# A change to a kernel

A Trainium2 kernel in raw Bass. Each change is traced through the code before it is run; then its result is given, and at the end why.

## The inputs

From the reference program:

~~~python
D_MODEL = 1024
BATCH = 1
SEQ = 256
DEPTH = 2
CHUNK = 64
Q_BLOCK = 128
RMS_EPS = 1e-6
FOX_HEADS = 4
FOX_HEAD_DIM = 64
DSA_HEADS = 4
DSA_HEAD_DIM = 64
DSA_KV_RANK = 128
IDX_HEADS = 8
IDX_HEAD_DIM = 32
IDX_TOPK = 256
RWKV_HEADS = 8
RWKV_HEAD_DIM = 64
RWKV_W_LORA = 64
RWKV_A_LORA = 64
RWKV_V_LORA = 32
RWKV_G_LORA = 128
RWKV_LN_EPS = 64e-5
FOX_W = FOX_HEADS * FOX_HEAD_DIM
DSA_W = DSA_HEADS * DSA_HEAD_DIM
RWKV_W = RWKV_HEADS * RWKV_HEAD_DIM
N_BRANCH = 3
GATE_W = N_BRANCH * D_MODEL
D_FF_DENSE = 2816
N_EXPERTS = 8
TOP_K_EXPERTS = 2
D_FF_EXPERT = 3584
FOX_COLS = (FOX_W, FOX_W, FOX_W, FOX_HEADS)
DSA_COLS = (DSA_W, DSA_KV_RANK, IDX_HEADS * IDX_HEAD_DIM, IDX_HEAD_DIM, IDX_HEADS)
RWKV_COLS = (RWKV_W, RWKV_W, RWKV_W, RWKV_W_LORA, RWKV_A_LORA, RWKV_G_LORA)
FOX_IN = sum(FOX_COLS)
DSA_IN = sum(DSA_COLS)
RWKV_IN = sum(RWKV_COLS)
D_IN = FOX_IN + DSA_IN + RWKV_IN + GATE_W
kernel_name = "hybrid_fox_dsa_rwkv7_moe_trunk"
~~~

The reference program's inputs, by name, type and shape:

~~~text
x: float32 [1, 256, 1024]
w_in: float32 [2, 1024, 6316]
b_gate: float32 [2, 3072]
g_mix: float32 [2, 1024]
fox_f_bias: float32 [2, 4]
dsa_kv_norm: float32 [2, 128]
dsa_w_uk: float32 [2, 4, 64, 128]
dsa_w_uv: float32 [2, 4, 128, 64]
rwkv_mu: float32 [2, 1792]
rwkv_w0: float32 [2, 512]
rwkv_w_up: float32 [2, 64, 512]
rwkv_a0: float32 [2, 512]
rwkv_a_up: float32 [2, 64, 512]
rwkv_g_up: float32 [2, 128, 512]
rwkv_k_k: float32 [2, 512]
rwkv_k_a: float32 [2, 512]
rwkv_r_k: float32 [2, 8, 64]
rwkv_ln_g: float32 [2, 512]
rwkv_ln_b: float32 [2, 512]
vres_down: float32 [1, 1024, 32]
vres_mu: float32 [1, 32]
vres_up: float32 [1, 32, 512]
vres_v0: float32 [1, 512]
p_fox: float32 [2, 256, 1024]
p_dsa: float32 [2, 256, 1024]
p_rwkv: float32 [2, 512, 1024]
w_out: float32 [2, 1024, 1024]
g_ffn: float32 [2, 1024]
ffn_w_gate: float32 [1, 1024, 2816]
ffn_w_up: float32 [1, 1024, 2816]
ffn_w_down: float32 [1, 2816, 1024]
router_w: float32 [1, 1024, 8]
router_b: float32 [1, 8]
moe_w_gate: float32 [1, 8, 1024, 3584]
moe_w_up: float32 [1, 8, 1024, 3584]
moe_w_down: float32 [1, 8, 3584, 1024]
g_final: float32 [1024]
~~~

## The kernel

This version passes the check below. Parts that the changes do not touch are left out, as marked.

~~~python
from contextlib import ExitStack
import concourse.bass as bass
from concourse import mybir
F32 = mybir.dt.float32
I32 = mybir.dt.int32
ALU = mybir.AluOpType
ACT = mybir.ActivationFunctionType
AX = mybir.AxisListType.X
PE_ENGINE = mybir.EngineType.PE
P = 128
D = 1024
KD = D // P
T = 256
NT = T // P
# ... lines 15 to 31 left out
NE = 8
# ... lines 33 to 36 left out
DECAY = 0.6065306597126334
# ... lines 38 to 42 left out
GROUPS = (NG, SCAP // 32)
NSLOT = sum(GROUPS)
NMAIN = NE // 2
HALVES = ((0, 512), (2048, 384))
# ... lines 47 to 52 left out
def trunk(nc, a, out):
    ctx = ExitStack()
    with ctx:
        base = (nc.sbuf_base + 63) // 64 * 64
        end = nc.sbuf_usable_end
        cursor = [base]
        def place(name, shape, at=None, dt=F32):
            n = 4
            for s in shape[1:]:
                n *= s
            if at is None:
                at = cursor[0]
                cursor[0] = (at + n + 31) // 32 * 32
            assert at + n <= end, (name, at + n, end)
            return nc.alloc_sbuf_tensor_at(name, shape, dt, offset=at)
# ... lines 68 to 77 left out
        ident = place("ident", [P, P])
        ones = place("ones", [P, P])
# ... lines 80 to 85 left out
        id32 = place("id32", [P, 32])
# ... lines 87 to 98 left out
        cst = place("cst", [P, 8])
        junk = place("junk", [P, 1])
        tokr = place("tokr", [P, NT])
# ... lines 102 to 104 left out
        rs = place("rs", [P, T])
        VA = place("VA", [P, P])
# ... lines 107 to 116 left out
        w_uk = place("w_uk", [P, DEPTH, 2, KV])
        w_uv = place("w_uv", [P, DEPTH, DH, HD])
# ... lines 119 to 124 stand in the diff
        h = place("h", [P, KD, T])
        grow = place("grow", [P, D], h0)
# ... lines 127 to 129 left out
        NS, NSE = 3, 8
# ... lines 131 to 137 left out
        nsq2 = place("nsq2", [P, KD, T], r1 + 16384)
# ... lines 139 to 144 left out
        rsb = place("rsb", [P, T], r1 + 93248)
        u34 = place("u34", [P, 512], r1 + 86016)
# ... lines 147 to 169 left out
        rq = rb + 16384
# ... lines 171 to 197 left out
        fz, ft, F8, nF8, cc, ccs, cn, ct, iq, ik, iw = (A3[n] for n in (
            "fz", "ft", "F8", "nF8", "cc", "ccs", "cn", "ct", "iq", "ik", "iw"))
        sc, wk, eq, cs, m8, cnt, st, crin = (A3[n] for n in (
# ... lines 201 to 203 left out
        nsqs = [place("nsq0", [P, KD, T], r1 + 32768), place("nsq1", [P, KD, T], moe0)]
# ... lines 205 to 210 left out
        ht = place("ht", [P, NT, D], mask0)
# ... lines 212 to 223 left out
        (SpT, Sl, Sp, lg, mr, sl, eqr, nr, gt, ex, pos) = (E[n] for n in (
            "SpT", "Sl", "Sp", "lg", "mr", "sl", "eqr", "nr", "gt", "ex", "pos"))
# ... lines 226 to 228 left out
        (tot, ekey, rank, small, place2, over, extra, cb, first, capx, count) = (E[n] for n in (
            "tot", "ekey", "rank", "small", "place2", "over", "extra", "cb", "first", "capx", "count"))
# ... lines 231 to 233 left out
        aT = [place(f"aT{g}", [P, 16, 32], at) for g, at in enumerate(
            (h0 + 4 * KD * 384, h0 + 4 * KD * 384 + 2048, moe0 + 4 * KD * 384))]
        banks = [ctx.enter_context(nc.psum_tensor(f"bank{i}", [P, 512], F32)) for i in range(8)]
        def sem(name):
            return ctx.enter_context(nc.semaphore(name))
        S = {n: sem(n) for n in (
            "consts", "rows_in", "gmix_in", "gmix", "tok_std", "tok_inv", "diag", "x_in", "smallw_in", "vecs", "sq_ready", "std_ready", "h_ready",
            "x_ready", "squares", "added", "fox_z", "fox_e", "fox_l", "fox_F", "max_ready", "exp_ready", "p_ready",
            "css", "cstd", "cn_ready", "sel_ready", "shift_ready", "k_ready", "tanh_ready", "masks", "amasks", "w_zero",
# ... lines 243 to 249 stand in the diff
            "ys_act", "ys_dve", "xg_full", "xg_done", "spt_full", "spt_done", "s_full", "x_done")}
        slot_full = [sem(f"slot_full{i}") for i in range(NSE)]
# ... lines 252 to 254 left out
        def need(eng, name, value):
            assert value > 0
            eng.wait_ge(S[name], value)
        def stepper(eng, name):
            n = [0]
            def step(ins):
                ins.then_inc(S[name], 1)
                n[0] += 1
# ... lines 263 to 268 left out
        filling = {}
        ring = [8]
        def open_bank(pe, name, b=None):
            if b is None:
                b = turn[0] % ring[0]
                turn[0] += 1
            if fills[b]:
                pe.wait_ge(bank_done[b], fills[b])
            fills[b] += 1
            filling[name] = (b, fills[b])
            return banks[b]
        def close_bank(ins, name):
            ins.then_inc(bank_full[filling[name][0]], 1)
        def take(eng, name):
            b, n = filling[name]
            eng.wait_ge(bank_full[b], n)
            return banks[b]
        def done(ins, name):
            ins.then_inc(bank_done[filling[name][0]], 1)
        def need_sb(eng, name):
            b, n = filling[name]
            eng.wait_ge(bank_done[b], n)
# ... lines 291 to 293 left out
        def open_slot(pe, name):
# ... lines 295 to 298 left out
            pe.wait_ge(slot_full[s], 16 * loads[s])
# ... lines 300 to 343 left out
        QUADS = ((1, 1), (0, 0), (1, 0), (0, 1))
# ... lines 345 to 348 left out
        def _(pe):
# ... lines 350 to 355 left out
            for tt, g in XPARTS:
                n = f"x{tt}{g}"
                b = v4(open_bank(pe, n))
                for j in range(4):
                    k = 4 * g + j
                    ins = nc.tensor.transpose(b[:, j, :], xt[:, tt, k * P:(k + 1) * P], ident[:, :])
                close_bank(ins, n)
            def vectors():
                need(pe, "rows_in", 16 * 14)
# ... lines 365 to 399 stand in the diff
                    ins = mm(o, w[:, k, c:c + n], rhs[:, k, :], start=k == 0, stop=k == nk - 1)
# ... lines 401 to 407 left out
            def probs_t(nm):
# ... lines 409 to 411 left out
                for hh in range(4):
                    ins = nc.tensor.transpose(b[:, hh, :], L0[:, hh, :], ident[:, :])
                close_bank(ins, n)
                need(pe, "p_ready", 2 * (2 * l + (nm == "d")) + 2)
                for kb in range(2):
                    n = f"{l}{nm}t{1 + kb}"
                    b = v4(open_bank(pe, n))
                    for hh in range(4):
                        ins = nc.tensor.transpose(b[:, hh, :], L1b[:, hh, kb * P:(kb + 1) * P], ident[:, :])
# ... lines 421 to 427 stand in the diff
                pair(L + "fk", w, 256)
# ... lines 429 to 627 left out
                for tt in range(NT):
                    b = v4(open_bank(pe, f"{l}vt{tt}"))
                    for j in range(4):
                        src = (mx[:, 8 + j] if l else vf[:, j])[:, tt * P:(tt + 1) * P]
# ... lines 632 to 708 left out
                        if n == 15:
                            close_bank(ins, f"{l}xl{q}")
# ... lines 711 to 717 stand in the diff
                    nm, src, off, g, j = fill.pop(0)
                    n = f"{l}{nm}{g}"
                    if nm == "pd" and g == 0 and j == 0:
                        pe.wait_ge(slot_full[load_at[L + "pa"][0]], 16 * load_at[L + "pa"][1])
# ... lines 722 to 749 left out
                for c in range(NC):
# ... lines 751 to 770 left out
                    if c < NC - 1:
# ... lines 772 to 778 left out
                        for j in range(4):
                            for u in range(2):
                                ins = mm(bz[hs(u), j * HD:(j + 1) * HD], bt[hs(q), tt, head(u, j)],
                                         SA[hs(q), tt, col(u, j)], start=False, stop=j == 3,
                                         skip_group_check=True)
# ... lines 784 to 843 left out
                            ins = mm(b[:, j, :], w[:, k, m * P:(m + 1) * P], yT[:, k, :], start=k == 0, stop=k == 3)
                    close_bank(ins, n)
# ... lines 846 to 877 stand in the diff
                        n = f"{l}xo{2 * s + g}"
                        b = v2(open_bank(pe, n))
                        for j in range(2):
                            for k in range(KD):
                                if s == 0 and g == 0 and j == 0 and k % 2 == 0:
                                    pe.wait_ge(S["merged"], 4 * l + k // 2 + 1)
                                ins = mm(b[:, j, :], w[:, k, 256 * g + P * j:256 * g + P * j + P], sq[:, k, :],
# ... lines 885 to 906 stand in the diff
                        if n % 4:
                            si = (loop_fill["d"][1] + n % 4 - 1) % NS
                            loads[si] += 1
                            dense_at[n] = (slots[si], slot_full[si], 16 * loads[si])
# ... lines 911 to 914 left out
                    def weights(n):
# ... lines 916 to 924 stand in the diff
                    def bank7(n, j):
                        w = 512 if MATS[n][1] < NCH - 1 else 256
                        b = open_bank(pe, f"dm{n}b{j}", 4 * (n % 2) + j)
                        return b[:, 0:w].rearrange("p (u r t) -> p u r t", u=2, t=P)
                    def plain(n, between=None):
                        a11, a12, _, _ = quarters(weights(n), n)
# ... lines 931 to 934 left out
                        block_of(o[:, 0], a11, lambda k: t[:, k, 0:P])
# ... lines 936 to 942 stand in the diff
                        o3 = bank7(n, 3)
                        pe.wait_ge(S["mix_ready"], 4 * n + 4)
                        pe.wait_ge(S["h_ready"], KD + 4)
                        block_of(o3[:, 1], s4, lambda k: h[:, 4 + k, P:T])
                        pe.wait_ge(S["hd_ready"], 2)
                        o2 = bank7(n, 2)
                        block_of(o2[:, 1], s1, lambda k: h[:, k, P:T])
                        close_bank(block_of(o2[:, 0], s3, lambda k: hd[:, 1, k, :]), f"dm{n}b2")
# ... lines 951 to 954 left out
                    def mixed(n):
# ... lines 956 to 961 left out
                        close_bank(block_of(o1[:, 0], s2, lambda k: hd[:, 0, k, :]), f"dm{n}b1")
                        o2 = bank7(n, 2)
                        block_of(o2[:, 1], s1, lambda k: h[:, k, P:T])
                        close_bank(block_of(o2[:, 0], s3, lambda k: hd[:, 1, k, :]), f"dm{n}b2")
                        pe.wait_ge(S["mix_ready"], 4 * n + 4)
                        ins = block_of(o3[:, 1], s4, lambda k: h[:, 4 + k, P:T])
                        close_bank(ins, f"dm{n}b3")
# ... lines 969 to 975 stand in the diff
                        if n > 1:
# ... lines 977 to 979 left out
                    for n in range(NGU, len(MATS)):
                        c = MATS[n][1]
                        a11, a12, _, a22 = quarters(weights(n), n)
# ... lines 983 to 986 left out
                        def product(i, w, rhs):
# ... lines 988 to 993 left out
                            for r in range(4):
                                for k in range(x_):
                                    ins = mm(v4(banks[i])[:, r, :], w[:, k, r * P:r * P + P], rhs[:, k, :],
                                             start=new and r == 0 and k == 0, stop=final and r == 3 and k == x_ - 1,
                                             skip_group_check=True)
# ... lines 999 to 1016 left out
                    for n in range(NGU):
                        dense_free[n] = (bank_full[filling[f"dm{n}b3"][0]], filling[f"dm{n}b3"][1])
                    for n in range(NGU, len(MATS) - 1):
                        dense_free[n] = (S["dense_used"], n - NGU + 1)
                    dense_free[len(MATS) - 1] = (bank_full[6], filling["da6"][1])
                    while turn[0] % 8 != 7:
# ... lines 1023 to 1040 stand in the diff
                turn[0] += 1
            loop_fill["e"] = (list(fills), list(loads))
# ... lines 1043 to 1069 left out
            def item(s, i, j, last=False, hint=False, first=False):
                ng, ahead, marked = GROUPS[s], GROUPS[1 - s], None
                half_at = (2 * NG * s, 2 * NG * s + ng)
                def slot(n):
                    if first:
                        room, full, count = early(2 * i + s, n)
                        pe.wait_ge(full, count)
                        return room
                    si, r = later_at(n), n // NSE
                    pe.wait_ge(slot_full[si], i * 96 + 16 * (loads[si] + early_loads[si] + 3 * s - 6 + r + 1))
                    return slots[si]
                def added(n):
# ... lines 1082 to 1188 left out
            last = GROUPS[-1]
# ... lines 1190 to 1200 left out
        def _(sp):
            def vec(tile, row, ap):
                n = ap.shape[0]
                sp.dma_start(rows[row:row + n, tile, :], ap).then_inc(S["rows_in"], 16)
            def lk(ap):
                return ap.rearrange("l (k p) -> (l k) p", p=P)
            sp.dma_start(xt[:, :, :], a["x"][0].rearrange("(t p) d -> p t d", p=P)).then_inc(S["x_in"], 16)
            sp.dma_start(rows[0:16, 0, :], lk(a["g_mix"])).then_inc(S["gmix_in"], 16)
            def load(name, width, views):
                s, n = load_at[name]
                if (s, n - 1) in before:
                    sm, v = before[(s, n - 1)]
                    sp.wait_ge(sm, v)
                for i, (dst, src) in enumerate(views(slots[s])):
                    assert i == 0
                    sp.dma_start(dst, src).then_inc(slot_full[s], 16)
            before = {load_at[n]: released[n] for n in released}
            def columns(l, c0, n):
                src = w_in[l].rearrange("(k p) n -> p k n", p=P)[:, :, c0:c0 + n]
# ... lines 1220 to 1239 left out
            for l in range(DEPTH):
                L = f"{l}"
                load(L + "w0", 512, columns(l, FOX0, 512))
                if l == 0:
# ... lines 1244 to 1256 left out
                    sp.dma_start(b_rt[:, :], a["router_b"].broadcast_to([P, NE])).then_inc(S["rows_in"], 16)
                s, n = load_at[L + "w1"]
                if (s, n - 1) in before:
                    sm, v = before[(s, n - 1)]
                    sp.wait_ge(sm, v)
                w = c3(slots[s], KD, 300)
                wv = w_in[l].rearrange("(k p) n -> p k n", p=P)
                sp.dma_start(w[:, :, 0:260], wv[:, :, FOX0 + 512:FOX0 + 772]).then_inc(slot_full[s], 16)
                sp.dma_start(w[:, :, 260:300], wv[:, :, DSA0 + 640:DSA0 + 680]).then_inc(S["w_tok"], 16)
                load(L + "w2", 384, columns(l, DSA0, 384))
                if l == 0:
                    need(sp, "fb_zero", 1)
                    need(sp, "w_zero", 2)
                    for dst, src in small:
                        sp.dma_start(dst, src, allow_slow_non_contiguous=True).then_inc(S["smallw_in"], 16)
# ... lines 1272 to 1277 left out
                    load(f"{l}g{i}", 512, columns(l, GATE0 + 512 * i, 512))
                s, n = load_at[L + "pa"]
# ... lines 1280 to 1287 stand in the diff
                    sp.wait_ge(sm, v)
                    w = c3(slots[s], k, SLOT // k)
                    k0 = k // 4
                    for i in range(4):
                        if after[i]:
                            take(sp, after[i])
                        ins = sp.dma_start(w[:, k0 * i:k0 * i + k0, :], src[:, k0 * i:k0 * i + k0, :])
                        if i < 3:
                            ins.then_inc(S[part], 16)
                        else:
                            ins.then_inc(slot_full[s], 16)
# ... lines 1299 to 1302 left out
                for s in range(2):
                    src = a["w_out"][l].rearrange("(k p) n -> p k n", p=P)[:, :, 512 * s:512 * s + 512]
                    load(f"{l}wo{s}", 512, lambda t: [(c3(t, KD, 512), src)])
                if l == 0:
                    ld, st0 = loop_fill["d"]
                    srcs = {w: a[f"ffn_w_{w}"][0].rearrange("(k p) n -> p k n", p=P) for w in ("gate", "up", "down")}
                    for n, (kind, c) in enumerate(MATS):
                        t, sm, v = loop_fill["w"][n]
                        cols = min(512, FF - 512 * c)
                        if n >= 4:
                            sp.wait_ge(*dense_free[n - 4])
                        elif n:
                            si = (st0 + n - 1) % NS
                            sp.wait_ge(*before[(si, ld[si])])
                        else:
                            sp.wait_ge(S["merged"], 4)
                        if kind == "down":
                            dst, src = c3(t, cols // P, D), srcs[kind][:, 4 * c:4 * c + cols // P, :]
                        else:
                            dst, src = c3(t, KD, cols), srcs[kind][:, :, 512 * c:512 * c + cols]
                        sp.dma_start(dst, src).then_inc(sm, 16)
# ... lines 1324 to 1336 left out
            def expert(e, free, where):
                n = 0
                for t_, half in ((mg, 0), (mu, 0), (mg, 1), (md, 0), (mu, 1), (md, 1)):
                    c0, width = HALVES[half]
                    nb_ = width // P
                    for q in range(4):
                        room, full = where(n)
                        if t_ is md:
                            r0 = c0 + nb_ * P * q
                            src = t_[bass.ds(e, 1), r0:r0 + nb_ * P, :].rearrange("o (p j) n -> o p j n", j=nb_)
                            dst = c3(room, nb_, D)
                        else:
                            src = t_[bass.ds(e, 1), :, 2 * q:2 * q + 2, c0:c0 + 4 * width]
                            dst = c3(room, 2, 4 * width)
                        free(n)
                        sp.dma_start(dst, src.rearrange("o p k n -> (o p) k n")).then_inc(full, 16)
                        n += 1
            sp.wait_ge(S["merged"], 8)
            def held(n, i):
# ... lines 1356 to 1361 left out
                if before:
                    sp.wait_ge(S["slots_used"], before[-1] + 1)
# ... lines 1364 to 1368 left out
                    need_sb(sp, "rt")
# ... lines 1370 to 1374 left out
            sp.wait_ge(S["tab_ready"], 2)
# ... lines 1376 to 1382 left out
            with sp.Fori(1, rest) as i:
                e = sp.value_load(tab[0:1, bass.ds(i + 1, 1)], min_val=0, max_val=NE - 1)
                def free(n):
                    sp.wait_ge(S["slots_used"], i * NLOAD + (NLOAD + n - NSE + 1))
                expert(e, free, later_place)
            for tt in range(NT):
                sp.wait_ge(S["out_tok"], 4 * tt + 4)
                sp.dma_start(out[0, tt * P:(tt + 1) * P, :], xt[:, tt, :]).then_inc(S["stored"], 16)
            sp.wait_ge(S["stored"], 16 * NT)
        @block.gpsimd
        def _(gp):
            count, sync = stepper(gp, "pool_step")
            def step(ins):
                count(ins)
                sync()
# ... lines 1398 to 1410 left out
            nc.gpsimd.memset(cst[:, 5:6], 0.0).then_inc(S["consts"], 1)
            def masks():
# ... lines 1413 to 1433 left out
                step(nc.gpsimd.tensor_copy(id64[0:64, :], ident[0:64, 0:64]))
                step(nc.gpsimd.tensor_copy(id64[64:128, :], ident[64:128, 64:128]))
# ... lines 1436 to 1441 stand in the diff
                    step(nc.gpsimd.memset(o, 1.0))
# ... lines 1443 to 1458 left out
                nc.gpsimd.memset(cst[:, 5:6], 0.0).then_inc(S["masks"], 1)
# ... lines 1460 to 1467 left out
            nc.gpsimd.memset(cst[:, 5:6], 0.0).then_inc(S["amasks"], 1)
            for l in range(DEPTH):
# ... lines 1470 to 1501 left out
                for g in range(1, 3):
                    gp.wait_ge(S["squares"], 4 * (2 * l + 1) + g + 1)
                    if g > 1:
                        gp.wait_ge(S["added"], 2 * l + 1)
                    nc.gpsimd.tensor_tensor(o[:, 0:2, :], o[:, 0:2, :], o[:, 2 * g:2 * g + 2, :],
                                            ALU.add).then_inc(S["added"], 1)
                gp.wait_ge(S["added"], 2 * l + 2)
        @block.scalar
        def _(act):
# ... lines 1511 to 1513 left out
            def copy(o, i, scale=1.0):
                return A(o, i, ACT.Copy, scale=scale)
            def evac(name, o, sel=lambda b: b[:, :], scale=1.0):
                b = take(act, name)
                done(copy(o, sel(b), scale), name)
            def norm_sq(n, dst, x_part):
                for g in range(4):
# ... lines 1521 to 1533 stand in the diff
                for tt in range(NT):
                    A(sq[:, 4 * tt:4 * tt + 4, :].rearrange("p k t -> p (k t)"), xt[:, tt, :], ACT.Square, scale=1 / 32,
                      accum_out=tokr[:, tt:tt + 1]).then_inc(S["squares"], 2)
                act.wait_ge(S["squares"], 2 * NT)
                A(tokr[:, :], tokr[:, :], ACT.Sqrt, bias=cst[:, 1:2]).then_inc(S["tok_std"], 1)
                for i, (tt, g) in enumerate(XPARTS):
# ... lines 1540 to 1547 stand in the diff
                    for hh in range(4):
                        A(buf[:, hh, :], buf[:, hh, :], ACT.Exp, bias=st[:, 2 * (n % 2) + part, 1, hh:hh + 1],
                          scale=0.125, accum_out=st[:, 2 * (n % 2) + part, 2, hh:hh + 1]
                          ).then_inc(S["exp_ready"], 1)
            for l in range(DEPTH):
# ... lines 1553 to 1570 left out
                A(ccs[:, :], b[:, 0:T], ACT.Square, scale=KV ** -0.5).then_inc(S["css"], 1)
# ... lines 1572 to 1578 left out
                A(ft[:, :], ft[:, :], ACT.Exp, scale=-1.0).then_inc(S["fox_e"], 1)
                need(act, "fox_e", l + 1)
                A(ft[:, :], ft[:, :], ACT.Ln, bias=cst[:, 4:5]).then_inc(S["fox_l"], 1)
# ... lines 1582 to 1630 left out
                for nm, o, v0 in (("zw", sg, 70), ("za", aa, 78)):
                    for g in range(2):
                        b = v2(take(act, f"{l}{nm}{g}"))
                        step(A(o[:, 2 * g, :], b[:, 0, :], ACT.Sigmoid, bias=VA[:, v0 + 4 * l + 2 * g:v0 + 4 * l + 2 * g + 1]))
                        done(A(o[:, 2 * g + 1, :], b[:, 1, :], ACT.Sigmoid,
                               bias=VA[:, v0 + 4 * l + 2 * g + 1:v0 + 4 * l + 2 * g + 2]), f"{l}{nm}{g}")
# ... lines 1637 to 1656 left out
                A(em[:, :, :].rearrange("p j (c t) -> p j c t", c=NC), cumc[:, :, :, 1:], ACT.Exp,
                  scale=DECAY).then_inc(S["exps_ready"], 1)
# ... lines 1659 to 1689 left out
                for g in range(2):
                    need_sb(act, f"{l}gm{g}")
                    A(ysq[:, 2 * g:2 * g + 2, :], ym[:, 2 * g:2 * g + 2, :], ACT.Square, scale=0.125).then_inc(S["gsq"], 1)
# ... lines 1693 to 1701 left out
                if l == 0:
# ... lines 1703 to 1709 left out
                    for c in range(NCH):
                        w = 4 * (256 if c < NCH - 1 else 128)
                        for j in (0, 2, 3):
                            need_sb(act, f"dm{2 * c}b{j}")
                        A(cgu[0][:, 0:w], cgu[0][:, 0:w], ACT.Silu).then_inc(S["sig_done"], 1)
                        if c < NCH - 1:
                            first_product(2 * c + 2)
                            first_product(2 * c + 3)
# ... lines 1718 to 1725 stand in the diff
                    evac(f"ht{tt}{g}", ht[:, tt, 512 * g:512 * g + 512], scale=rst[:, tt:tt + 1])
            need(act, "route", 1)
            for tt in range(NT):
                ins = A(ex[:, tt, :], lg[:, tt, :], ACT.Exp, bias=nr[:, tt:tt + 1])
                ins.then_inc(S["route_e"], 1)
            def selection(s, i):
                act.wait_ge(S["spt_full"], i * 3 + (2 * s + 1))
                A(SpT[:, 0:2, :], v2(banks[3]), ACT.Copy).then_inc(S["spt_done"], 1)
                if s == 0:
                    act.wait_ge(S["spt_full"], i * 3 + 2)
                    A(SpT[:, 2, :], banks[4][:, 0:256], ACT.Copy).then_inc(S["spt_done"], 1)
            def item(s, i, j=None, last=False):
# ... lines 1738 to 1740 left out
                def silu(half):
                    width = HALVES[half][1]
                    for g in range(ng):
# ... lines 1744 to 1753 left out
                        A(gs[:, g, 0:width], banks[g][:, 0:width], ACT.Silu).then_inc(S["gs_done"], 1)
# ... lines 1755 to 1762 left out
                A(Ys[:, 0:2, :], v2(banks[6]), ACT.Copy).then_inc(S["ys_act"], 1)
# ... lines 1764 to 1771 left out
            for tt in range(NT):
# ... lines 1773 to 1777 left out
                A(frs[:, tt:tt + 1], frs[:, tt:tt + 1], ACT.Sqrt, bias=cst[:, 1:2]).then_inc(S["fin_ready"], 1)
        @block.vector
        def _(dve):
            V = nc.vector
            tt_ = V.tensor_tensor
            step, sync = stepper(dve, "vector_step")
# ... lines 1784 to 1796 stand in the diff
            def raw_part(o, i, g0, m):
                n = i.shape[2]
                tt_(o, i, VA[:, g0:g0 + m].unsqueeze(2).broadcast_to([P, m, n]), ALU.mult).then_inc(S["xr_ready"], 1)
            done(V.tensor_copy(VA[:, 0:16], take(dve, "gmix")[:, 0:16]), "gmix")
# ... lines 1801 to 1813 stand in the diff
                                                     op0=ALU.mult, op1=ALU.mult)
                    else:
# ... lines 1816 to 1823 stand in the diff
                if n == 0:
                    b = take(dve, "vecs")
                    step(V.tensor_copy(VA[:, 0:126], b[:, 0:126]))
                    done(V.tensor_copy(VB[:, 0:52], b[:, 128:180]), "vecs")
                    need_sb(dve, "vecs")
            def scores(l, nm, n, mask):
                for part, (buf, nk) in enumerate(((L0, P), (L1b, T))):
                    s_ = st[:, 2 * (n % 2) + part]
# ... lines 1832 to 1848 left out
            for l in range(DEPTH):
# ... lines 1850 to 1897 left out
                for r in range(TOPK // 8):
                    for qt in range(NT):
                        src = (sc if r == 0 else wk)[:, qt, 0:nks[qt]]
                        step(V.max(m8[:, qt, :], src))
                    sync()
                    if r < TOPK // 8 - 1:
                        for qt in range(NT):
                            src = (sc if r == 0 else wk)[:, qt, 0:nks[qt]]
# ... lines 1906 to 1983 left out
                need_sb(dve, L + "ks")
# ... lines 1985 to 2144 left out
                if l == 0:
                    def mix(n, part):
                        t, sm, v = loop_fill["w"][n]
                        a11, a12, a21, a22 = quarters(t, n)
# ... lines 2149 to 2181 left out
                V.memset(cst[:, 6:7], 0.0).then_inc(S["x_ready"], 1)
                if l == 0:
# ... lines 2184 to 2244 left out
                    def quad_raw(i):
                        kh, tt = QUADS[i]
# ... lines 2247 to 2257 left out
                    done(tt_(x22, x22, v4(banks[4]), ALU.add), "da4")
# ... lines 2259 to 2261 left out
                    for i, (o, b) in enumerate(((x11, "da1"), (x21, "da5"), (x12, "da6"))):
                        if i == 2:
                            sync()
                        done(tt_(o, o, v4(take(dve, b)), ALU.add), b)
# ... lines 2266 to 2282 stand in the diff
            sync()
            step(V.memset(mr[:, :, 2:8], 3e38))
# ... lines 2285 to 2289 left out
            tt_(sl[:, :, :], lg[:, :, :], eqr[:, :, :], ALU.not_equal).then_inc(S["route_c"], 1)
            need(dve, "route_c", 1)
            def pick(where, ng, c0=0):
# ... lines 2293 to 2295 left out
            V.memset(cst[:, 6:7], 0.0).then_inc(S["av_done"], 3)
# ... lines 2297 to 2299 left out
            done(V.tensor_copy(tot[:, :], b[:, 2 * NE:3 * NE]), "cn")
            sync()
            pick(lambda t: pos[:, t, 0:1], NG, 1).then_inc(S["sel_item"], 1)
            need_sb(dve, "cn")
# ... lines 2304 to 2307 left out
            def turn_slots(g):
                V.transpose(xg[:, g, :, :].rearrange("p k c -> p (k c)"), banks[g][:, 0:256]).then_inc(S["xg_done"], 1)
# ... lines 2310 to 2355 left out
            V.tensor_copy(tab[0:1, NPOS:NPOS + 2], count[:, :]).then_inc(S["tab_ready"], 1)
# ... lines 2357 to 2460 left out
~~~

## The check

Each version is built for the chip and then run in the instruction-level simulator with its race detector on. The run must end, and the outputs must be finite and agree with the reference within bounds. A version can fail by a data race, a semaphore race, a deadlock, NaN or inf, wrong values, a read of memory that it has not written, or a refusal by the build. The simulator fills memory that was never written with NaN and refuses most reads of bytes that still belong to an earlier tile.

## Change 1, to the kernel above

~~~diff
--- before.py
+++ after.py
@@ -119,6 +119,7 @@
         lora1 = cursor[0]
         w_rt = place("w_rt", [P, KD, NE])
         b_rt = place("b_rt", [P, NE])
+        esel = place("esel", [P, NE])
         rst = place("rst", [P, NT])
         x = place("x", [P, KD, T])
         h0 = cursor[0]
@@ -243,7 +244,7 @@
             "cum_ready", "ksq", "kinv", "kk_ready", "rk_ready", "exps_ready", "ar_ready", "ginv",
             "v_ready", "lo_ready", "t_first", "ti_ready", "t_copied", "x_copied", "gn_ready", "gsq", "gstd", "o_ready", "merged",
             "rel_used", "hid_ready", "gates_in", "hT_done", "route", "route_e", "route_x",
-            "route_g", "route_n", "xw_ready", "std_tok", "rs_tok", "route_c", "sel_item",
+            "route_g", "route_n", "xw_ready", "rsb_ready", "rs_tok", "route_c", "sel_item",
             "out_tok", "stored", "vector_step", "scalar_step", "pool_step",
             "tab_ready", "g_row", "fin_full", "fin_sq", "fin_sum", "xslot_full", "xr_ready", "dense_used", "mix_ready", "hd_ready", "hid_mix", "p1_done", "sig_done", "fin_ready", "x_final", "pa_half", "f_w", "g5_part", "pb_part", "w_tok", "fb_zero",
             "slots_used", "gate_full", "gs_done", "up_full", "av_done", "t_full", "aT_done", "d_full",
@@ -365,35 +366,41 @@
                 b = open_bank(pe, "vecs")
                 nc.tensor.transpose(b[:, 0:126], rows[0:126, 0, :], ident[0:126, 0:126])
                 close_bank(nc.tensor.transpose(b[:, 128:180], rows[0:52, 1, :], ident[0:52, 0:52]), "vecs")
-            def norm(n):
+            def strip_sums(b, src, ks, c0, c1, first=False, last=False):
+                for i, k in enumerate(ks):
+                    r = slice(32 * i, 32 * i + 32)
+                    ins = mm(b[r, c0:c1], ones[:, 0:32], src[:, k, c0:c1], start=first, stop=last,
+                             skip_group_check=True)
+                return ins
+            def quad_sums(b, i):
+                kh, tt = QUADS[i]
+                pe.wait_ge(S["squares"], 4 * 2 + i + 1)
+                return strip_sums(b, nsq2, range(4 * kh, 4 * kh + 4), tt * P, tt * P + P, i == 0, i == 3)
+            def spread(n):
+                b = open_bank(pe, f"ss{n}")
                 if n:
-                    b = open_bank(pe, f"st{n}")
-                    for i, (kh, tt) in enumerate(QUADS):
-                        pe.wait_ge(S["squares"], 4 * n + i + 1)
-                        for k in range(4 * kh, 4 * kh + 4):
-                            ins = mm(b[:, tt:tt + 1], nsq2[:, k, tt * P:(tt + 1) * P], ones[:, 0:1],
-                                     start=i == 0 and k == 4 * kh, stop=i == 3 and k == 4 * kh + 3,
-                                     skip_group_check=True)
-                    close_bank(ins, f"st{n}")
-            def token_sums(b, src, ks, first, last):
-                for k in ks:
-                    for tt in range(NT):
-                        ins = mm(b[:, tt:tt + 1], src[:, k, tt * P:(tt + 1) * P], ones[:, 0:1],
-                                 start=first and k == ks[0] and tt == 0, stop=last and k == ks[-1],
-                                 skip_group_check=True)
-                return ins
-            def spread(n):
-                pe.wait_ge(S["diag"], 2 * (n + 1))
-                b = open_bank(pe, f"ss{n}")
-                close_bank(mm(b[:, 0:T], ones[:, :], rs[:, :], start=True, stop=True), f"ss{n}")
+                    need_sb(pe, f"st{n}")
+                    close_bank(mm(b[:, 0:T], ones[:, :], u34[:, 0:T], start=True, stop=True), f"ss{n}")
+                else:
+                    pe.wait_ge(S["diag"], 2)
+                    close_bank(mm(b[:, 0:T], ones[:, :], rs[:, :], start=True, stop=True), f"ss{n}")
             def first_pair(name, w, n):
+                if n:
+                    st = open_bank(pe, f"st{n}")
+                    for i in range(3):
+                        quad_sums(st, i)
                 b = v2(open_bank(pe, name))
                 ks = (4, 5, 6, 7, 0, 1, 2, 3) if n else range(KD)
                 for i, k in enumerate(ks):
                     if i in (0, 4):
                         pe.wait_ge(S["xr_ready"], (11 + i // 4) if n else 2 + i // 2)
                     mm(b[:, 0, :], w[:, k, 0:P], xr[:, k, :], start=i == 0, stop=i == KD - 1)
-                spread(n)
+                    if n and i == 2:
+                        close_bank(quad_sums(st, 3), f"st{n}")
+                    if n and i == 4:
+                        spread(n)
+                if not n:
+                    spread(n)
                 close_bank(unit(b[:, 1, :], w, P, P, xr), name)
             def unit(o, w, c, n, rhs=h, nk=KD):
                 for k in range(nk):
@@ -421,7 +428,6 @@
                     close_bank(ins, n)
             for l in range(DEPTH):
                 L = f"{l}"
-                norm(2 * l)
                 w = c3(open_slot(pe, L + "w0"), KD, 512)
                 first_pair(L + "fq", w, 2 * l)
                 pe.wait_ge(S["h_ready"], KD * (2 * l + 1))
@@ -711,7 +717,7 @@
                 wb = c3(open_slot(pe, L + "pa"), 4, D)
                 fill = [("pf", oF, 0, g, j) for g in range(4) for j in range(2)]
                 fill += [("pd", oD, 2, g, j) for g in range(4) for j in range(2)]
-                need(pe, "pa_half", 16 * (l + 1))
+                need(pe, "pa_half", 48 * (l + 1))
                 need_sb(pe, L + "fo")
                 need_sb(pe, L + "do")
                 def filler():
@@ -846,32 +852,33 @@
                 free_slot(L + "pb", f"{l}pr3")
                 ssn = 2 * l + 1
                 tok = {}
-                def sums(ks):
-                    for tt in range(NT):
-                        for k in ks:
-                            ins = mm(tok["rt"][:, 2 * NE + tt:2 * NE + tt + 1], nsqs[1][:, k, tt * P:(tt + 1) * P],
-                                     ones[:, 0:1], start=False, stop=False, skip_group_check=True)
-                    return ins
-                def routed(g):
+                def turned(g):
                     pe.wait_ge(S["xw_ready"], g + 1)
-                    if g == 0:
-                        tok["rt"] = open_bank(pe, "rt")
                     if g % 2 == 0:
                         for tt in range(NT):
                             tok[tt] = v4(open_bank(pe, f"ht{tt}{g // 2}"))
-                    ks = range(2 * g, 2 * g + 2)
                     for tt in range(NT):
-                        for k in ks:
-                            mm(tok["rt"][:, tt * NE:(tt + 1) * NE], h[:, k, tt * P:(tt + 1) * P], w_rt[:, k, :],
-                               start=g == 0 and tt == 0 and k == 0, stop=False, skip_group_check=True)
-                    if g == 3:
-                        pe.wait_ge(S["squares"], 4 * ssn + g + 1)
-                        close_bank(sums(ks), "rt")
+                        turn_part(g, tt)
+                def turn_part(g, tt):
+                    for k in range(2 * g, 2 * g + 2):
+                        ins = nc.tensor.transpose(tok[tt][:, k % 4, :], h[:, k, tt * P:(tt + 1) * P], ident[:, :])
+                    if g % 2:
+                        close_bank(ins, f"ht{tt}{g // 2}")
+                def logits(gg_):
+                    pe.wait_ge(S["xw_ready"], 2 * gg_ + 2)
+                    if gg_ == 0:
+                        tok["rl"] = open_bank(pe, "rl", 7)
+                    for r in range(4):
+                        k = 4 * gg_ + r
+                        ins = mm(tok["rl"][32 * r:32 * r + 32, 0:T], w_rt[:, 4 * gg_:4 * gg_ + 4, :], h[:, k, :], start=gg_ == 0, stop=gg_ == 1, skip_group_check=True)
+                    if gg_:
+                        close_bank(ins, "rl")
+                def by_token(name, b, src, pick, n):
+                    o = open_bank(pe, name, b)
                     for tt in range(NT):
-                        for k in ks:
-                            ins = nc.tensor.transpose(tok[tt][:, k % 4, :], h[:, k, tt * P:(tt + 1) * P], ident[:, :])
-                        if g % 2:
-                            close_bank(ins, f"ht{tt}{g // 2}")
+                        ins = mm(o[:, n * tt:n * tt + n], src[:, tt * P:(tt + 1) * P], pick,
+                                 start=tt == 0, stop=tt == NT - 1, skip_group_check=True)
+                    close_bank(ins, name)
                 for s in range(2):
                     w = c3(open_slot(pe, f"{l}wo{s}"), KD, 512)
                     for g in range(2):
@@ -885,22 +892,28 @@
                                          start=k == 0, stop=k == KD - 1)
                         close_bank(ins, n)
                         if l and (s or g) and s + g < 2:
-                            routed(2 * s + g - 1)
+                            turned(2 * s + g - 1)
+                            if s:
+                                logits(0)
                     free_slot(f"{l}wo{s}", f"{l}xo{2 * s + 1}")
                 if l:
-                    routed(2)
+                    turned(2)
                     pe.wait_ge(S["added"], 4)
-                    sums(range(2))
-                    routed(3)
-                else:
-                    b = open_bank(pe, f"st{ssn}")
-                    pe.wait_ge(S["added"], 2)
-                    token_sums(b, nsqs[0], range(2), True, False)
+                    pe.wait_ge(S["squares"], 4 * ssn + 4)
+                    close_bank(strip_sums(open_bank(pe, "rq", 0), nsqs[1], (0, 1, 6, 7), 0, T, True, True), "rq")
+                    logits(1)
+                    turn_part(3, 0)
+                    need_sb(pe, "rq")
+                    by_token("rt", 3, SpT[:, 0, :], id32[:, 0:1], 1)
+                    need_sb(pe, "rl")
+                    by_token("lt", 7, SpT[:, 1, :], esel[:, :], NE)
+                    turn_part(3, 1)
                 if l == 0:
-                    st_bank = b
                     def last_sums():
+                        st = open_bank(pe, f"st{ssn}")
+                        pe.wait_ge(S["added"], 2)
                         pe.wait_ge(S["squares"], 4 * ssn + 4)
-                        close_bank(token_sums(st_bank, nsqs[0], range(KD - 2, KD), False, True), f"st{ssn}")
+                        close_bank(strip_sums(st, nsqs[0], (0, 1, 6, 7), 0, T, True, True), f"st{ssn}")
                     loop_fill["d"] = (list(loads), sturn[0] % NS)
                     dense_at = {}
                     for n in range(len(MATS)):
@@ -916,9 +929,11 @@
                         t, sm, v = dense_at[n]
                         pe.wait_ge(sm, v)
                         return t
-                    def block_of(o, w, rhs, count=4):
+                    def block_of(o, w, rhs, count=4, between=None):
                         n = w.shape[2] // P
                         for r in range(n):
+                            if r and between is not None:
+                                between()
                             for k in range(count):
                                 ins = mm(o[:, r, :], w[:, k, r * P:r * P + P], rhs(k), start=k == 0, stop=k == count - 1)
                         return ins
@@ -936,7 +951,8 @@
                         if n == 0:
                             between()
                             pe.wait_ge(S["xr_ready"], 8)
-                        close_bank(block_of(o[:, 1], a12, lambda k: t[:, 4 + k, 0:P]), f"dm{n}b0")
+                        close_bank(block_of(o[:, 1], a12, lambda k: t[:, 4 + k, 0:P],
+                                            between=None if n else lambda: spread(1)), f"dm{n}b0")
                     def mixed_first(n):
                         _, _, _, a22 = quarters(weights(n), n)
                         s1, s2, s3, s4 = mixes(n)
@@ -969,7 +985,6 @@
                     for n in range(NGU):
                         if n == 0:
                             plain(0, last_sums)
-                            spread(1)
                             plain(1)
                             mixed_first(0)
                             continue
@@ -1023,18 +1038,17 @@
                         turn[0] += 1
             def hold_clock(n):
                 for i in range(n):
-                    mm(banks[filling["1xo3"][0]][:, 0:T], ident[:, :], x[:, i, :], start=True, stop=True)
-            need_sb(pe, "1xo3")
-            hold_clock(3)
+                    mm(banks[0][:, 0:T], ident[:, :], x[:, i, :], start=True, stop=True)
+            hold_clock(2)
             need(pe, "route_c", 1)
-            b = open_bank(pe, "cn")
+            b = open_bank(pe, "cn", 4)
             mm(b[:, 0:2 * NE].rearrange("p (t e) -> p t e", t=NT), upto[:, :], sl[:, :, :],
                start=True, stop=False, skip_group_check=True)
             mm(b[:, NE:3 * NE].rearrange("p (t e) -> p t e", t=NT), ones[:, :],
                sl[:, 0:1, :].broadcast_to([P, NT, NE]), start=False, stop=False, skip_group_check=True)
             close_bank(mm(b[:, 2 * NE:3 * NE], ones[:, :], sl[:, 1, :], start=False, stop=True,
                           skip_group_check=True), "cn")
-            hold_clock(2)
+            hold_clock(1)
             for i in range(4):
                 need_sb(pe, f"ht{i // 2}{i % 2}")
             while turn[0] % 8:
@@ -1280,8 +1294,14 @@
                 sm, v = before[(s, n - 1)]
                 sp.wait_ge(sm, v)
                 w = c3(slots[s], 4, D)
-                sp.dma_start(w[:, 0:2, :], a["p_fox"][l].rearrange("(k p) n -> p k n", p=P)).then_inc(S["pa_half"], 16)
-                sp.dma_start(w[:, 2:4, :], a["p_dsa"][l].rearrange("(k p) n -> p k n", p=P)).then_inc(slot_full[s], 16)
+                for k, after in enumerate((f"{l}x1", f"{l}z1", f"{l}x2", f"{l}z2")):
+                    take(sp, after)
+                    src = a["p_dsa" if k > 1 else "p_fox"][l].rearrange("(k p) n -> p k n", p=P)
+                    ins = sp.dma_start(w[:, k:k + 1, :], src[:, k % 2:k % 2 + 1, :])
+                    if k < 3:
+                        ins.then_inc(S["pa_half"], 16)
+                    else:
+                        ins.then_inc(slot_full[s], 16)
                 def paced(name, part, k, src, after):
                     s, n = load_at[name]
                     sm, v = before[(s, n - 1)]
@@ -1436,6 +1456,7 @@
                 for r in range(4):
                     o = slice(32 * r, 32 * r + 32)
                     step(nc.gpsimd.tensor_copy(id32[o, :], ident[o, o]))
+                    step(nc.gpsimd.tensor_copy(esel[o, :], ident[o, 40 * r:40 * r + NE]))
                 for lv in range(NLEV):
                     bs = 1 << lv
                     o = lev128[:, lv, :].rearrange("p (n b) -> p n b", b=2 * bs)[:, :, bs:]
@@ -1521,13 +1542,15 @@
                     x_part(g)
                     A(dst[:, 2 * g:2 * g + 2, :], x[:, 2 * g:2 * g + 2, :], ACT.Square,
                       scale=1 / 32).then_inc(S["squares"], 1)
-                step(A(junk[:, :], cst[:, 4:5], ACT.Sqrt))
+                    if g == 2:
+                        step(A(junk[:, :], cst[:, 4:5], ACT.Sqrt))
             def dense_sq():
                 for i, (kh, tt) in enumerate(QUADS):
                     need_sb(act, ("da4", "da1", "da5", "da6")[i])
                     q = (slice(0, P), slice(4 * kh, 4 * kh + 4), slice(tt * P, tt * P + P))
                     A(nsq2[q], x[q], ACT.Square, scale=1 / 32).then_inc(S["squares"], 1)
-                step(A(junk[:, :], cst[:, 4:5], ACT.Sqrt))
+                    if i == 0:
+                        step(A(junk[:, :], cst[:, 4:5], ACT.Sqrt))
             def norm_tok():
                 A(junk[:, :], cst[:, 4:5], ACT.Sqrt)
                 need(act, "x_in", 16)
@@ -1540,8 +1563,9 @@
                     act.wait_ge(S["xr_ready"], i + 1)
                     evac(f"x{tt}{g}", x[:, 4 * g:4 * g + 4, tt * P:(tt + 1) * P], v4)
             def norm_std(n):
-                b = take(act, f"st{n}")
-                done(A(tokr[:, :], b[:, 0:NT], ACT.Sqrt, bias=cst[:, 1:2]), f"st{n}")
+                evac(f"st{n}", u34[:, 0:T], lambda b: b[:, 0:T])
+                b = take(act, f"ss{n}")
+                done(A(rs[:, :], b[:, 0:T], ACT.Sqrt, bias=cst[:, 1:2], scale=1 / 32), f"ss{n}")
             def exps(n, l):
                 for part, buf in enumerate((L0, L1b)):
                     need(act, "max_ready", 2 * n + part + 1)
@@ -1718,8 +1742,9 @@
                     b = take(act, "da0")
                     act.wait_ge(S["hid_ready"], NCH)
                     done(A(fin7[:, 0, :], b[:, :], ACT.Copy), "da0")
+            evac("rq", SpT[:, 0, :], lambda b: b[:, 0:T])
             b = take(act, "rt")
-            A(rst[:, :], b[:, 2 * NE:2 * NE + NT], ACT.Sqrt, bias=cst[:, 1:2]).then_inc(S["std_tok"], 1)
+            done(A(rst[:, :], b[:, 0:NT], ACT.Sqrt, bias=cst[:, 1:2]), "rt")
             need(act, "rs_tok", 1)
             for tt in range(NT):
                 for g in range(2):
@@ -1784,13 +1809,10 @@
             def col(t, c):
                 return t[:, c:c + 1]
             need(dve, "consts", 1)
-            def factor(n):
-                if n:
-                    need_sb(dve, f"st{n}")
-                else:
-                    need(dve, "tok_std", 1)
+            def factor():
+                need(dve, "tok_std", 1)
                 V.reciprocal(tokr[:, :], tokr[:, :]).then_inc(S["tok_inv"], 1)
-                need(dve, "tok_inv", n + 1)
+                need(dve, "tok_inv", 1)
                 for t in range(NT):
                     V.tensor_scalar(rs[:, t * P:(t + 1) * P], ident[:, :], tokr[:, t:t + 1], None,
                                     ALU.mult).then_inc(S["diag"], 1)
@@ -1801,13 +1823,17 @@
             need_sb(dve, "gmix")
             for i, (t, g) in enumerate(XPARTS):
                 if i == 3:
-                    factor(0)
+                    factor()
                 raw_part(xr[:, 4 * g:4 * g + 4, t * P:(t + 1) * P], v4(take(dve, f"x{t}{g}")), 4 * g, 4)
             dve.wait_ge(S["xr_ready"], 4)
             def norm(n, g0):
                 if n:
-                    factor(n)
-                r = take(dve, f"ss{n}")[:, 0:T]
+                    need_sb(dve, f"ss{n}")
+                    V.reciprocal(rsb[:, :], rs[:, :]).then_inc(S["rsb_ready"], 1)
+                    need(dve, "rsb_ready", n)
+                    r = rsb[:, :]
+                else:
+                    r = take(dve, "ss0")[:, 0:T]
                 for k in ((4, 5, 6, 7, 0, 1, 2, 3) if n == 1 else range(KD)):
                     if n == 1:
                         ins = V.scalar_tensor_tensor(out=h[:, k, :], in0=x[:, k, :], scalar=col(VA, g0 + k), in1=r,
@@ -1816,8 +1842,9 @@
                         ins = tt_(h[:, k, :], xr[:, k, :], r, ALU.mult)
                     ins.then_inc(S["h_ready"], 1)
                 dve.wait_ge(S["h_ready"], KD * (n + 1))
-                done(V.tensor_copy(rsb[:, :], r), f"ss{n}")
-                need_sb(dve, f"ss{n}")
+                if n == 0:
+                    done(V.tensor_copy(rsb[:, :], r), "ss0")
+                    need_sb(dve, "ss0")
                 if n != 1:
                     q = f"{n // 2}fq"
                     done(tt_(fq[:, :, :], v2(take(dve, q)), rsb[:, :].unsqueeze(1).broadcast_to([P, 2, T]), ALU.mult), q)
@@ -2266,17 +2293,18 @@
                         need_sb(dve, b)
                         quad_raw(i + 1)
                     dve.wait_ge(S["xr_ready"], 12)
-            need(dve, "std_tok", 1)
+            done(V.tensor_copy(SpT[:, 1, :], take(dve, "rl")[:, 0:T]), "rl")
+            need_sb(dve, "rt")
             V.reciprocal(rst[:, :], rst[:, :]).then_inc(S["rs_tok"], 1)
             need(dve, "rs_tok", 1)
-            b = take(dve, "rt")
+            b = take(dve, "lt")
             for t in range(NT):
                 ins = V.scalar_tensor_tensor(out=lg[:, t, :], in0=b[:, t * NE:(t + 1) * NE], scalar=rst[:, t:t + 1],
                                              in1=b_rt[:, :], op0=ALU.mult, op1=ALU.add)
                 if t == 0:
                     step(ins)
-            done(ins, "rt")
-            need_sb(dve, "rt")
+            done(ins, "lt")
+            need_sb(dve, "lt")
             sync()
             for t in range(NT):
                 step(V.max(mr[:, t, :], lg[:, t, :]))
~~~

### Trace

1. Hunks in order.
 - `esel` [P, 8], 32 bytes, is placed after `b_rt`; semaphore `std_tok` becomes `rsb_ready`.
 - PE: `norm`/`token_sums` go; `strip_sums`, `quad_sums`, a new `spread` and `first_pair` arrive (banks `st{n}`, `ss{n}`; buffers `nsq2`, `u34`, `rs`).
 - `pa_half` target goes 16 to 48; SP splits `pa` into four DMAs paced by `take`.
 - `routed` becomes `turned`, `logits`, `by_token` (banks 7, 0, 3, 7; `SpT`).
 - `last_sums` opens `st1` itself; `spread(1)` moves inside `plain(0)`.
 - `hold_clock` uses bank 0; `cn` uses bank 4.
 - Pool writes `esel`; ACT moves the junk Sqrt, rewrites `norm_std`, evacuates `rq`; DVE `norm` and the routing head change.

2. Do the strips sum correctly? `mm(b[r, c0:c1], ones[:, 0:32], src[:, k, c0:c1])` has K=128, M=32, output starting at partition 0, 32, 64 or 96, which the Trainium skill lists as legal column tiles. Each row of strip i receives the whole partition sum for its k. `quad_sums` i=0 is (1,1): k=4..7, columns 128:256, start set on each strip, clearing that bank's bits on its own quadrant. i=1 (0,0) writes columns 0:128 with bits clear, so it overwrites; i=2 (1,0) adds k=4..7 there; i=3 (0,1) adds k=0..3 to 128:256. All eight k are counted for both token tiles.

3. Scale: ACT copies `st` into `u34[:, 0:T]`; `ones[:, :]` sums 128 rows, each strip 32 equal rows, giving 32 times the total. `scale=1 / 32` undoes it before the bias `cst[:, 1:2]`. The squares already carry 1/1024.

4. Handshake for n=2. PE waits squares 9, 10, 11, opens `fq`, runs i=0..2, waits squares 12, closes `st2`. At i=4 it opens `ss2` and waits for `st2` done, which comes from ACT's evac. ACT's squares need `da4, da1, da5, da6`, all finished by DVE adds that wait on earlier PE banks. Does `xr_ready` 11 or 12 need PE progress? The DVE loop printed needs only those banks. No cycle.

5. DVE: `need_sb(dve, f"ss{n}")` follows ACT's Sqrt into `rs`; the reciprocal writes `rsb`; `rsb_ready` is 1 at n=1 and 2 at n=2, and the wait is n. It covers the same-engine read hazard. For n=0 the PSUM path and `done` remain. `rs` was last read by PE in `ss0`, and PE's later `ss1` fill is what ACT waits for, so its rewrite is ordered.

6. n=1: `last_sums` waits `added` 2 and squares 8. Pool adds slices 2:4 and 4:6 into 0:2, so (0, 1, 6, 7) covers all k. `spread(1)` runs between r=0 and r=1 of `a12`, outside an open accumulation, in another bank. Could `ss1` fall on bank 0, still held by `dm0b0`? That would hang, but the turn count needs left-out opens. Counting the printed ones gives no such landing, and this remains unproved.

7. Other users of `u34` are in left-out lines. At n=2 ACT writes it after all `da` banks were consumed; at n=1 before any mix product of the dense phase can follow `norm(1)`. Printed lines show no clash.

8. `pa`: k=0, 1, 2 add 16 each to `pa_half`, 48 per layer, matching `48 * (l + 1)`; k=3 gives `slot_full` its single 16. PE waits for the slot count before the first `pd`, so the k=3 part is covered. Shapes [P,1,D] match. `take(sp, after)` names such as `0x1` are opened in left-out lines; the loads PE needs before them precede `pa` on SP as printed.

9. Routing logits. Strip r gets `w_rt[:, 4g:4g+4, :]` (32 columns) against h k=4g+r; the wanted rows are 8r+e, partition 40r+e. `esel[o, :]` copies `ident[o, 40r:40r+8]`: for r=0..3 partitions 0-7, 40-47, 80-87, 120-127, each inside its own strip. So `by_token` selects the right products, accumulated over g=0 and 1. `esel` is synced by `step` before `masks` is raised, beside `id32`.

10. `xw_ready`: `turned(0)` waits 1, `turned(1)` 2, `logits(0)` 2, `turned(2)` 3, `logits(1)` 4; `turn_part(3, ·)` follows that last wait. The removed wait of `routed(3)` is thus kept.

11. `rt`: `id32[:, 0:1]` is 1 at partitions 0, 32, 64, 96, taking one row per strip; no factor 32. `rq` waits `added` 4 and squares 16.

12. Bank deadlock: `ht` banks are evacuated only after `rs_tok`, so they must not be 0, 3 or 7. Turn order is xo0, xo1, ht00, ht10, xo2, xo3, ht01, ht11 from base t. Base 7 gives ht 1, 2, 5, 6 and xo 7, 0, 3, 4; base 3 gives ht 5, 6, 1, 2. Both leave 0, 3, 4, 7 to finished `xo` banks. The base itself depends on left-out opens, but the four chosen numbers fit exactly these two bases.

13. Order at the head: ACT evacuates `rq`, PE waits it, fills `rt`; DVE copies `rl`, PE waits it, fills `lt`; ACT roots `rst` with `done`, DVE's `need_sb(dve, "rt")` precedes the reciprocal; `lt` closes with `done` plus `sync`. No wait on `std_tok` is left in the printed code. Could `SpT` overlay `nsqs[1]`? ACT writes after `rq` full and DVE after `rl` full, both past PE's last strip read.

14. `hold_clock` writes bank 0 after PE's `need_sb(pe, "rq")`, which replaces the `1xo3` wait; `x` is complete since squares reached 16. `cn` in bank 4 waits through `open_bank`. The moved junk Sqrt only changes when the table loads; Square follows it harmlessly, being a cheap filler function present in every set.

15. Weighing: arithmetic, counts and handshakes close. The riskiest new access is the early reuse of `SpT` and the fixed banks; `need_sb(pe, "rq")` and `need_sb(pe, "rl")` close the order, with hidden bank bases and `u34` aliasing the remaining doubt. The forecast is a pass.

Verdict before the run: it passes the check (chance of passing: 77 in 100).

### Result

The version passed the check. It also gave the right result on a Trainium2 chip.

## Why change 1 passed

A near version was refused by the build:

~~~text
AssertionError: matmul: the stationary operand (lhsT) lowers to [[64, 128], [0, 4], [1, 8]], which must be a [K, M] pattern with exactly one free dimension (got 3 dims including the partition dim); slice or rearrange lhsT so its free dims merge (the compiler back end: "RHS AP can only have one free dimension")
  line 2485, in kernel: trunk(nc, aps, o)
  line 348, in trunk: @block.tensor
  line 897, in _: logits(0)
  line 872, in logits: ins = mm(tok["rl"][32 * r:32 * r + 32, 0:T], w_rt[:, k:k + 1, :].broadcast_to([P, 4, NE]),
~~~

From that version to this one:

~~~diff
--- before.py
+++ after.py
@@ -120,4 +120,5 @@
         w_rt = place("w_rt", [P, KD, NE])
         b_rt = place("b_rt", [P, NE])
+        esel = place("esel", [P, NE])
         rst = place("rst", [P, NT])
         x = place("x", [P, KD, T])
@@ -870,12 +871,11 @@
                     for r in range(4):
                         k = 4 * gg_ + r
-                        ins = mm(tok["rl"][32 * r:32 * r + 32, 0:T], w_rt[:, k:k + 1, :].broadcast_to([P, 4, NE]),
-                                 h[:, k, :], start=gg_ == 0, stop=gg_ == 1, skip_group_check=True)
+                        ins = mm(tok["rl"][32 * r:32 * r + 32, 0:T], w_rt[:, 4 * gg_:4 * gg_ + 4, :], h[:, k, :], start=gg_ == 0, stop=gg_ == 1, skip_group_check=True)
                     if gg_:
                         close_bank(ins, "rl")
-                def by_token(name, b, src, n):
+                def by_token(name, b, src, pick, n):
                     o = open_bank(pe, name, b)
                     for tt in range(NT):
-                        ins = mm(o[:, n * tt:n * tt + n], src[:, tt * P:(tt + 1) * P], id32[:, 0:n],
+                        ins = mm(o[:, n * tt:n * tt + n], src[:, tt * P:(tt + 1) * P], pick,
                                  start=tt == 0, stop=tt == NT - 1, skip_group_check=True)
                     close_bank(ins, name)
@@ -905,7 +905,7 @@
                     turn_part(3, 0)
                     need_sb(pe, "rq")
-                    by_token("rt", 3, SpT[:, 0, :], 1)
+                    by_token("rt", 3, SpT[:, 0, :], id32[:, 0:1], 1)
                     need_sb(pe, "rl")
-                    by_token("lt", 7, SpT[:, 1, :], NE)
+                    by_token("lt", 7, SpT[:, 1, :], esel[:, :], NE)
                     turn_part(3, 1)
                 if l == 0:
@@ -1457,4 +1457,5 @@
                     o = slice(32 * r, 32 * r + 32)
                     step(nc.gpsimd.tensor_copy(id32[o, :], ident[o, o]))
+                    step(nc.gpsimd.tensor_copy(esel[o, :], ident[o, 40 * r:40 * r + NE]))
                 for lv in range(NLEV):
                     bs = 1 << lv
~~~

The easiest place to break is the stationary operand of the new `logits` matmul. The near version passed `w_rt[:, k:k + 1, :].broadcast_to([P, 4, NE])`, which the message shows as [[64, 128], [0, 4], [1, 8]]. A step of 0 over 4 cannot merge with a step of 1 over 8, and the builder demands "exactly one free dimension". That rule comes from the message.

The passing line uses `w_rt[:, 4 * gg_:4 * gg_ + 4, :]`. With `w_rt` placed as [P, KD, NE], its free dims are [8, 4] and [1, 8], which merge into one run of 32.

The price is that strip r now holds four different weight blocks against the single `h[:, k, :]` with k = 4 * gg_ + r. Only block r is wanted, at rows 8r to 8r+7 of the strip, so partitions 40r to 40r+7. `esel[o, :]`, copied from `ident[o, 40 * r:40 * r + NE]`, has its ones at 0-7, 40-47, 80-87 and 120-127, and `by_token("lt", 7, SpT[:, 1, :], esel[:, :], NE)` therefore sums just the wanted products. The old `id32[:, 0:n]` would, by the code, select block 0 in every strip and give wrong logits; not run.

The trace in hindsight. The forecast was right. Step 9 decided the values: its partitions 0-7, 40-47, 80-87 and 120-127 recount correctly. It counted "32 columns" but never tested whether the stationary operand's free dims merge, the point on which the near version was refused.

Step 14's "present in every set" goes beyond the Trainium skill, which names relu, copy, identity and abs as such fillers.

Step 6's "no such landing" shows no count and, with step 12's bank base, rests on left-out opens. Steps 4, 7, 8 and 13 also lean partly on left-out lines (`quad_raw`, `u34` users, the paced banks, the place of `SpT`). The pass settles these doubts for the checker, and the correct chip result agrees. Strip sums, the factor 32 and the 48 hold on recount.

To carry over. When a matmul's stationary operand becomes a multi-dimensional slice or broadcast, check that its free dims merge into one. If unwanted products come along, recount which partitions the later selection matrix picks.
